# A change to a kernel

A Trainium2 kernel in raw Bass. Each change is traced through the code before it is run; then its result is given, and at the end why.

## The inputs

From the reference program:

~~~python
D_MODEL = 1024
BATCH = 1
SEQ = 256
DEPTH = 2
HEAD_DIM = 64
MLA_HEADS = 8
MLA_Q_RANK = 192
MLA_KV_RANK = 128
MLA_NOPE = 64
MLA_ROPE = 32
MLA_V = 64
ROPE_THETA = 10000.0
FOX_HEADS = 8
DSA_HEADS = 8
IDX_HEADS = 8
IDX_DIM = 32
DSA_MAX_TOPK = 256
N_BRANCH = 3
BRANCH_WIDTH = MLA_HEADS * MLA_V
D_FF = 2816
CONV_WIDTH = 3
Q_BLOCK = 128
LN_EPS = 1e-5
RMS_EPS = 1e-6
DEEPNORM_ALPHA = (2 * DEPTH) ** 0.25
DEEPNORM_BETA = (8 * DEPTH) ** -0.25
SPLIT_SIZES = (
    MLA_Q_RANK, MLA_KV_RANK, MLA_ROPE,
    FOX_HEADS * HEAD_DIM, FOX_HEADS * HEAD_DIM, FOX_HEADS * HEAD_DIM, FOX_HEADS,
    DSA_HEADS * HEAD_DIM, HEAD_DIM, HEAD_DIM,
    IDX_HEADS * IDX_DIM, IDX_DIM, IDX_HEADS,
    N_BRANCH * D_MODEL,
)
D_IN = sum(SPLIT_SIZES)
kernel_name = 'hybrid_mla_fox_dsa_deepnorm'
_drawn_inputs = setup_inputs
def setup_inputs(seed: int = 0) -> dict:
    key = jax.random.key(seed)
    ks = jax.random.split(key, 20)
    f32 = jnp.float32
    nrm = lambda k, shape, scale: jax.random.normal(k, shape, f32) * scale
    x = nrm(ks[0], (BATCH, SEQ, D_MODEL), 1.0)
    start = jax.random.randint(ks[1], (BATCH, 1), 0, 1024, dtype=jnp.int32)
    positions = start + jnp.arange(SEQ, dtype=jnp.int32)[None, :]
    w_in = nrm(ks[2], (DEPTH, D_MODEL, D_IN), D_MODEL ** -0.5)
    b_gate = nrm(ks[3], (DEPTH, N_BRANCH, D_MODEL), 0.02)
    b_forget = 1.0 + 3.0 * jax.random.uniform(ks[4], (DEPTH, FOX_HEADS), f32)
    mla_q_norm = 1.0 + nrm(ks[5], (DEPTH, MLA_Q_RANK), 0.02)
    mla_kv_norm = 1.0 + nrm(ks[6], (DEPTH, MLA_KV_RANK), 0.02)
    mla_w_uq = nrm(ks[7], (DEPTH, MLA_Q_RANK, MLA_HEADS * (MLA_NOPE + MLA_ROPE)), MLA_Q_RANK ** -0.5)
    mla_w_ukv = nrm(ks[8], (DEPTH, MLA_KV_RANK, MLA_HEADS * (MLA_NOPE + MLA_V)), MLA_KV_RANK ** -0.5)
    w_branch = nrm(ks[9], (DEPTH, N_BRANCH, BRANCH_WIDTH, D_MODEL), DEEPNORM_BETA * BRANCH_WIDTH ** -0.5)
    w_out = nrm(ks[10], (DEPTH, D_MODEL, D_MODEL), DEEPNORM_BETA * D_MODEL ** -0.5)
    ln1_g = 1.0 + nrm(ks[11], (DEPTH, D_MODEL), 0.02)
    ln1_b = nrm(ks[12], (DEPTH, D_MODEL), 0.02)
    ffn_w_up = nrm(ks[13], (DEPTH, D_MODEL, 2 * D_FF), D_MODEL ** -0.5)
    ffn_conv_w = nrm(ks[14], (DEPTH, CONV_WIDTH, D_FF), CONV_WIDTH ** -0.5)
    ffn_conv_b = nrm(ks[15], (DEPTH, D_FF), 0.02)
    ffn_w_down = nrm(ks[16], (DEPTH, D_FF, D_MODEL), DEEPNORM_BETA * D_FF ** -0.5)
    ln2_g = 1.0 + nrm(ks[17], (DEPTH, D_MODEL), 0.02)
    ln2_b = nrm(ks[18], (DEPTH, D_MODEL), 0.02)
    return {'x': x, 'positions': positions, 'w_in': w_in, 'b_gate': b_gate, 'b_forget': b_forget,
            'mla_q_norm': mla_q_norm, 'mla_kv_norm': mla_kv_norm, 'mla_w_uq': mla_w_uq, 'mla_w_ukv': mla_w_ukv,
            'w_branch': w_branch, 'w_out': w_out, 'ln1_g': ln1_g, 'ln1_b': ln1_b,
            'ffn_w_up': ffn_w_up, 'ffn_conv_w': ffn_conv_w, 'ffn_conv_b': ffn_conv_b, 'ffn_w_down': ffn_w_down,
            'ln2_g': ln2_g, 'ln2_b': ln2_b}
def setup_inputs(seed=0):
    import zlib
    import numpy as np
    out = dict(_drawn_inputs(seed))
    spreads = {}
    factors = {'b_gate': 8.0, 'mla_q_norm': 8.0, 'mla_kv_norm': 8.0, 'ffn_conv_b': 8.0}
    for name, (base, spread) in spreads.items():
        noise = np.random.default_rng([zlib.crc32(name.encode()), seed]).standard_normal(out[name].shape)
        drawn = base * np.exp(spread * noise) if base else spread * noise
        out[name] = __import__('jax').numpy.asarray(drawn.astype(out[name].dtype))
    for name, factor in factors.items():
        out[name] = (out[name] * factor).astype(out[name].dtype)
    return out
~~~

## The kernel

This version passes the check below. Parts that the changes do not touch are left out, as marked.

~~~python
from contextlib import ExitStack
import numpy as np
import concourse.bass as bass
from concourse import mybir
F32 = mybir.dt.float32
F32R = mybir.dt.float32r
BF16 = mybir.dt.bfloat16
I32 = mybir.dt.int32
ACT = mybir.ActivationFunctionType
ALU = mybir.AluOpType
AX = mybir.AxisListType
P = 128
T = 256
NT = T // P
DM = 1024
KD = DM // P
H = 8
NB = 3
HD = 64
ROPE = 32
HALF = ROPE // 2
QK = HD + ROPE
QR = 192
KVR = 128
IH, IDIM = 8, 32
# ... lines 26 to 28 left out
DEPTH = 2
# ... lines 30 to 35 left out
TOK_COLS = [(C_CQ, QR + KVR + ROPE), (C_SV, HD), (C_FL, H), (C_IW, IH)]
Z_CQ, Z_CKV, Z_KR = 0, QR, QR + KVR
Z_SV, Z_FL, Z_IW = QR + KVR + ROPE, QR + KVR + ROPE + HD, QR + KVR + ROPE + HD + H
ZW = Z_IW + IH
PANEL = 2048
A_AT, FV_AT, FQ_AT, UQ_AT, FK_AT, KEYS_AT, IQ_AT, UKV_AT, SQ_AT = 0, 2, 4, 6, 7, 9, 10, 11, 12
GATE_AT = 14
BR_AT = GATE_AT + NB * KD // 2
OUT_AT = BR_AT + 2 * NB
UP_AT = OUT_AT + 4
DOWN_AT = UP_AT + FT
DOWN_K = [4, 3, 3, 3, 3, 3, 3]
NP = DOWN_AT + 2 * len(DOWN_K)
NGATED = 4
NHI, NLO = 4, 6
# ... lines 51 to 56 left out
SLOTS = NB * H
# ... lines 58 to 64 stand in the diff
B_TOK = ((0, 1), (2, 3))
# ... lines 66 to 68 left out
B_KV = ((0, 1), (2, 3))
B_CUM = 4
B_BIAS = (4, 5)
B_INDEX = (0, 1, 2, 3)
# ... lines 73 to 79 stand in the diff
FEATURE_NO = {p: sum(n for q, n in FEATURES if q < p) for p, _ in FEATURES}
# ... lines 81 to 87 stand in the diff
    feature_product=7, features_by_act=10, features_by_dve=5,
    latent_squares=1, latent_rms=1, latents_normed=1, latents_turned=1, latents_scaled=1, latents_hi=1, latents_lo=1,
    mla_q_product=1, mla_q_ready=NT, rotations_ready=1, queries_rotated=1, rotated=1, mla_kv_product=3,
# ... lines 91 to 99 stand in the diff
    merged_lo_ready=KD,
# ... lines 101 to 103 left out
def build_program(nc, x, positions, w_in, b_gate, b_forget, q_norm, kv_norm, w_uq, w_ukv, w_branch, w_out,
                  ln1_g, ln1_b, w_up, conv_w, conv_b, w_down, ln2_g, ln2_b, out):
    ctx = ExitStack()
    with ctx:
        def sb(name, shape, dt=F32):
            return ctx.enter_context(nc.sbuf_tensor(name, shape, dt))
        def sem(name):
            return ctx.enter_context(nc.semaphore(name))
# ... lines 112 to 117 stand in the diff
        s_x_hi_ready = sem("x_hi_ready")
        s_x_lo_ready = sem("x_lo_ready")
        s_vectors_turned = sem("vectors_turned")
        s_vectors_ready = sem("vectors_ready")
# ... lines 122 to 149 left out
        s_decay_spread = sem("decay_spread")
# ... lines 151 to 157 stand in the diff
        s_gate_ready = sem("gate_ready")
        s_head_turned = sem("head_turned")
        s_head_ready = sem("head_ready")
# ... lines 161 to 166 stand in the diff
        s_turned_odd_ready = sem("turned_odd_ready")
# ... lines 168 to 185 left out
        s_hidden_hi_ready = sem("hidden_hi_ready")
# ... lines 187 to 193 stand in the diff
        s_const = ctx.enter_context(nc.semaphore("constants_ready"))
        s_setup = ctx.enter_context(nc.semaphore("setup_steps"))
# ... lines 196 to 201 stand in the diff
            return l > 0 and p in EARLY
        def turn_of(l, p):
            return l * NP + p - sum((m, q) < (l, p) for m in range(1, DEPTH) for q in EARLY)
        def slot_of(l, p, n):
            return n + p - A_AT if is_early(l, p) else turn_of(l, p) % n
# ... lines 207 to 212 left out
        ps = ctx.enter_context(nc.psum_tensor("ps", [P, 8, 512], F32))
# ... lines 214 to 217 left out
        x_tok = sb("x_tok", [P, NT, DM])
        xt_hi = sb("xt_hi", [P, KD, T], F32R)
        xt_lo = sb("xt_lo", [P, KD, T], F32R)
        ident = sb("ident", [P, P])
# ... lines 222 to 224 left out
        dist = sb("dist", [P, NT, T])
        cos = sb("cos_t", [P, NT, HALF])
        sin = sb("sin_t", [P, NT, HALF])
        ang = sb("ang", [P, NT, HALF])
        angc = sb("angc", [P, NT, HALF])
        vecs = sb("vecs", [P, P])
        vec_t = sb("vec_t", [P, P])
        bg2 = sb("bg2", [P, NB * KD])
        bfor = sb("bfor", [P, H])
        eps = sb("eps", [P, 2])
        with ExitStack() as over:
# ... lines 236 to 243 stand in the diff
        V_END = V_KN + 1
        def sized(stack):
            return lambda name, shape, dt=F32: stack.enter_context(nc.sbuf_tensor(name, shape, dt))
        with ExitStack() as att:
            sa = sized(att)
            z1 = sa("z1", [P, NT, ZW])
            gates_early = sa("gates_early", [P, SLOTS // 2, T])
            with ExitStack() as over:
                so = sized(over)
                rel_first = so("rel_first", [P, 4, T])
# ... lines 254 to 305 left out
        with ExitStack() as ffn:
# ... lines 307 to 320 left out
            scratch = sf("scratch", [P, 4])
            with ExitStack() as over:
                early_raw = over.enter_context(nc.sbuf_tensor("early_raw", [P, 2, 4 * ZW], F32))
# ... lines 324 to 329 stand in the diff
            pos_c = ss("pos_c", [P, NT])
            freq = ss("freq", [P, HALF])
            turns = ss("turns", [P, NT, HALF])
        SPAN = (slice(0, P), slice(P, 3 * P))
        ROUND = 1.5 * 2 ** 23
        TWO_PI = (6.28125, 0.0019340515136718750, float(np.float32(2 * np.pi - 6.28125 - 0.0019340515136718750)))
        PI_BELOW = 3.1415925
# ... lines 337 to 339 left out
        def panel_raw(l, p):
            return early_raw[:, p - A_AT, :] if is_early(l, p) else raw[:, slot_of(l, p, NLO), :]
        def panel_lo(l, p):
            return early_lo[:, p - A_AT, :] if is_early(l, p) else w_lo[:, slot_of(l, p, NLO), :]
        def panel_hi(l, p):
            return early_hi[:, p - A_AT, :] if is_early(l, p) else w_hi[:, slot_of(l, p, NHI), :]
# ... lines 346 to 354 left out
        def even_slot_pair(s, lag):
            i, odd = divmod(s - lag, 2)
            return [i] if not odd and 0 <= i < PAIRS else []
# ... lines 358 to 363 left out
        def keys_values(c, t):
            src = ps[:, B_KV[c][t], :].rearrange("p (h n) -> p h n", n=2 * HD)
            k = k_tok[:, t, 4 * QK * c:4 * QK * (c + 1)].rearrange("p (h n) -> p h n", n=QK)
            v = v_tok[:, t, 4 * HD * c:4 * HD * (c + 1)].rearrange("p (h n) -> p h n", n=HD)
            return k[:, :, 0:HD], src[:, :, 0:HD], v, src[:, :, HD:2 * HD]
        def proj_psum(u):
            return ps[:, B_PROJ[u % len(B_PROJ)], 0:T]
# ... lines 371 to 380 stand in the diff
        def view(flat, k, ncol, k0=0, nk=None):
            nk = k - k0 if nk is None else nk
            return flat[:, 0:k * ncol].rearrange("p (k n) -> p k n", k=k)[:, k0:k0 + nk, :]
        def halves(l, p):
# ... lines 385 to 428 left out
            if p < DOWN_AT:
# ... lines 430 to 435 stand in the diff
                    for i in range(2)]
        def panel_extents(p):
# ... lines 438 to 445 left out
            if p >= DOWN_AT:
                return [(P, slice(0, 512 * DOWN_K[(p - DOWN_AT) % len(DOWN_K)]))]
            return [(P, slice(0, PANEL))]
# ... lines 449 to 469 stand in the diff
        def _(pe):
            def product(dst, a_hi, a_lo, b_hi, b_lo, first, last):
                pe.matmul(dst, a_hi, b_hi, start=first, stop=False)
                pe.matmul(dst, a_hi, b_lo, start=False, stop=False)
                return pe.matmul(dst, a_lo, b_hi, start=False, stop=last)
            def panel(l, p, k, ncol):
                pe.wait_ge(s_weights_lo, at("weights_lo", l, p + 1))
                return view(panel_hi(l, p), k, ncol), view(panel_lo(l, p), k, ncol)
            def token_half(l, p, t, k_of, nk, ncol, lhs, dst, first, last):
                whi, wlo = view(panel_hi(l, p), nk, ncol), view(panel_lo(l, p), nk, ncol)
# ... lines 480 to 484 left out
            def by_token(l, p, k_of, nk, ncol, lhs, banks, first, last):
                pe.wait_ge(s_weights_lo, at("weights_lo", l, p + 1))
                for t in range(NT):
                    yield t, token_half(l, p, t, k_of, nk, ncol, lhs, ps[:, banks[t], 0:ncol], first, last)
            def one_token_first(l, panels, lhs, turn):
                for t in range(NT):
                    for n, (p, c, k_of, nk, first, last) in enumerate(panels):
# ... lines 492 to 498 left out
                        if t == 1:
                            ins.then_inc(s_panel_used, 1)
                        elif last:
                            ins.then_inc(s_residual_product, 1)
            def keep_clock_up(bank, n):
                for _ in range(n):
# ... lines 505 to 514 stand in the diff
                                           ident[:])
# ... lines 516 to 525 stand in the diff
            def token_panel_half(l, t, chunk, half):
                first, ncol = ((A_AT, ZW), (FV_AT, H * HD))[chunk]
                if t == 0:
                    pe.wait_ge(s_weights_lo, at("weights_lo", l, first + half + 1))
                pe.wait_ge(s_x_lo_ready, at("x_lo_ready", l, 2 * t + half + 1))
# ... lines 531 to 646 left out
            def head_operands(l, h):
                if h == 0:
                    pe.wait_ge(s_rotated, at("rotated", l, 1))
                    pe.wait_ge(s_queries_rotated, at("queries_rotated", l, 1))
                    pe.wait_ge(s_features_by_act, at("features_by_act", l, 10))
                else:
                    pe.wait_ge(s_head_ready, at("head_ready", l, h))
                for t in range(NT):
                    pe.transpose(ps[0:QK, B_QK, P * t:P * t + P], q_tok[:, t, QK * h:QK * h + QK], ident[:])
                    ins = pe.transpose(ps[0:QK, B_QK, T + P * t:T + P * t + P], k_tok[:, t, QK * h:QK * h + QK], ident[:])
                ins.then_inc(s_head_turned, 1)
# ... lines 658 to 748 left out
            def turn_up(l, f):
                pe.wait_ge(s_up_tokens_ready, at("up_tokens_ready", l, UP_BY_TOKEN + f + 1))
                for i in range(2):
                    for t in range(NT):
                        ins = pe.transpose(ps[:, B_UP[f % len(B_UP)], T * i + P * t:T * i + P * t + P],
                                           u_tok[:, t, f, P * i:P * i + P], ident[:])
                ins.then_inc(s_up_turned, 1)
# ... lines 756 to 774 stand in the diff
# ... lines 775 to 798 left out
# ... lines 799 to 806 stand in the diff
                        scores(l, i)
                    for i in even_slot_pair(s, LAG_T):
# ... lines 809 to 840 left out
        def _(act):
            def split_hi(l, p):
                if l == DEPTH:
                    return
                act.wait_ge(loaded[slot_of(l, p, NLO)], loaded_count(l, p))
                if used_before(l, p, NHI):
                    act.wait_ge(s_panel_used, used_before(l, p, NHI))
                for n, cols in panel_extents(p):
                    ins = act.activation(panel_hi(l, p)[0:n, cols], panel_raw(l, p)[0:n, cols], ACT.Copy)
                ins.then_inc(s_weights_hi, 1)
# ... lines 851 to 894 left out
            def head_out(l, h):
                act.wait_ge(s_head_turned, at("head_turned", l, h + 1))
                if h >= 2:
                    act.wait_ge(s_scores_ready, at("scores_ready", l, 4 + h // 2))
                act.activation(qks[0:QK, h % 2, :, :], ps[0:QK, B_QK, :].rearrange("p (a t) -> p a t", a=2),
                               ACT.Copy).then_inc(s_head_ready, 1)
# ... lines 901 to 940 left out
            def load_vectors(l):
# ... lines 942 to 950 left out
                ):
                    act.dma_start(dst, src).then_inc(s_vecs, 16)
            def load_norm(l, g, b):
# ... lines 954 to 982 stand in the diff
# ... lines 983 to 1017 left out
                    if p == FV_AT + 1:
                        act.wait_ge(s_forget_logits_ready, at("forget_logits_ready", l, 1))
                        act.activation(fe[:], fe[:], ACT.Exp)
                        act.drain()
                        act.activation(fl[:], fe[:], ACT.Ln, bias=1.0).then_inc(s_forget_logs_ready, 1)
                features_out(l, SQ_AT + 1)
# ... lines 1024 to 1031 stand in the diff
                        softmax_exp(l, i, 0)
# ... lines 1033 to 1045 stand in the diff
                split_hi(l, OUT_AT + 1)
# ... lines 1047 to 1097 left out
                if l < DEPTH - 1:
# ... lines 1099 to 1106 stand in the diff
                dve.wait_ge(s_weights_hi, at("weights_hi", l, p + 1))
                for n, cols in panel_extents(p):
                    ins = dve.tensor_tensor(panel_lo(l, p)[0:n, cols], panel_raw(l, p)[0:n, cols],
                                            panel_hi(l, p)[0:n, cols].bitcast(F32), ALU.subtract)
                ins.then_inc(s_weights_lo, 1)
            def x_lo(l, j, t, half):
                dve.wait_ge(s_x_hi_ready, at("x_hi_ready", l, 4 * j + 2 * t + half + 1))
                dst, src = x_half(t, half)
# ... lines 1115 to 1175 left out
            def rotate_keys(l):
# ... lines 1177 to 1180 left out
                dve.tensor_copy(kt[:, :, :, HD:QK],
                                kr[:, :, None, :].broadcast_to([P, NT, H, ROPE])).then_inc(s_rotated, 1)
            def forget_logits(l):
                dve.drain()
                dve.tensor_tensor(fx[:], z1[:, :, Z_FL:Z_FL + H], bfor[:, None, :].broadcast_to([P, NT, H]), ALU.add)
                dve.drain()
                dve.scalar_tensor_tensor(fe[:], fx[:], -1.0, fx[:], ALU.mult, ALU.min).then_inc(s_forget_logits_ready, 1)
# ... lines 1188 to 1210 stand in the diff
                dve.match_replace(ixw[:, SPAN[t]], top8[:], ixw[:, SPAN[t]], TAKEN)
            def selection(l):
                dve.drain()
                dve.tensor_scalar(selm[:], ixw[:], (LOWEST + TAKEN) / 2, MASKED, ALU.is_gt, ALU.mult)
                dve.drain()
                dve.tensor_tensor(selm[:], selm[:], mask3[:], ALU.add)
            def row_least(l, i):
                b, j = divmod(i, 4)
                dve.wait_ge(s_scores_ready, at("scores_ready", l, i + 1))
                if i >= 2:
# ... lines 1221 to 1228 stand in the diff
                        src, dst = ps[:, B_S[a], SPAN[t]], prob[:, i % 2, a, SPAN[t]]
                        if b == DSA:
                            dve.scalar_tensor_tensor(dst, dist[:, t, 0:P * (t + 1)], 2.0 ** -(8 * (h + 1) / H), src,
                                                     ALU.mult, ALU.add)
                    if b == DSA:
                        dve.drain()
                    for t in range(NT):
                        src, dst = ps[:, B_S[a], SPAN[t]], prob[:, i % 2, a, SPAN[t]]
                        if b == DSA:
                            src = dst
                        if b == FOX:
                            more = decay_first[:, h, :] if t == 0 else decay[:, h, :]
                        else:
                            more = (None, mask3, selm)[b][:, SPAN[t]]
# ... lines 1243 to 1256 stand in the diff
            def outputs_lo(l, i):
                dve.wait_ge(s_outputs_hi_ready, at("outputs_hi_ready", l, i + 1))
                hi, lo = outputs(i)
                dve.tensor_tensor(lo, ps[:, B_O, 0:T], hi.bitcast(F32),
                                  ALU.subtract).then_inc(s_outputs_lo_ready, 1)
            def merge(l, q, tiles=range(4)):
                n, c = divmod(q, 2)
                if q == 0 and 0 in tiles:
                    dve.wait_ge(s_gate_ready, at("gate_ready", l, SLOTS))
                for jj in tiles:
                    u, gate = KD * n + 4 * c + jj, KD * W_BRANCH[n] + 4 * c + jj
                    if jj == 3:
                        dve.wait_ge(s_panel_used, at("panel_used", l, BR_AT + q + 1))
                    else:
                        dve.wait_ge(s_proj_product, at("proj_product", l, 3 * q + jj + 1))
                    if u >= KD + NGATED:
                        dve.wait_ge(s_merged_added, at("merged_added", l, u - KD - NGATED + 1))
                    dst = merged[:, u, :] if n == 0 else gated[:, u % NGATED, :]
                    dve.scalar_tensor_tensor(dst, gate_at(gate), 1.0, proj_psum(u), ALU.add,
                                             ALU.mult).then_inc(s_proj_gated, 1)
# ... lines 1277 to 1319 left out
            def hidden(l, f, buf, first):
# ... lines 1321 to 1323 left out
                dve.tensor_tensor(hf[:, buf, :], ge[:, buf, :], ps[:, B_UP[f % len(B_UP)], T:2 * T], ALU.mult).then_inc(s_hidden_ready, 1)
            def hidden_lo(l, f, buf):
# ... lines 1326 to 1331 stand in the diff
            dve.drain()
# ... lines 1333 to 1373 stand in the diff
                    if p in (FK_AT, FK_AT + 1):
                        fox_keys(l, p)
                    if p == KEYS_AT:
# ... lines 1377 to 1383 stand in the diff
                    if p == 1:
# ... lines 1385 to 1402 left out
                        log_forget(l)
# ... lines 1404 to 1430 stand in the diff
                merged_lo(l, 1)
                split_lo(l, OUT_AT + 1)
# ... lines 1433 to 1484 left out
        def _(pool):
# ... lines 1486 to 1492 left out
            pool.tensor_copy(ident_b[:], ident[:]).then_inc(s_const, 1)
# ... lines 1494 to 1496 left out
                                         pattern=[[-1, P]], channel_multiplier=1)
# ... lines 1498 to 1518 stand in the diff
                        pool.wait_ge(s_merged_added, at("merged_added", l, u - 2 * KD + 1))
                    pool.tensor_tensor(merged[:, u % KD, :], merged[:, u % KD, :], gated[:, u % NGATED, :],
                                       ALU.add).then_inc(s_merged_added, 1)
# ... lines 1522 to 1533 left out
~~~

## The check

Each version is built for the chip and then run in the instruction-level simulator with its race detector on. The run must end, and the outputs must be finite and agree with the reference within bounds. A version can fail by a data race, a semaphore race, a deadlock, NaN or inf, wrong values, a read of memory that it has not written, or a refusal by the build. The simulator fills memory that was never written with NaN and refuses most reads of bytes that still belong to an earlier tile.

## Change 1, to the kernel above

~~~diff
--- before.py
+++ after.py
@@ -58,7 +58,7 @@
 PAIRS = SLOTS // 2
 FOX, MLA, DSA = 0, 1, 2
 W_BRANCH = (1, 0, 2)
-LAG_S, LAG_E, LAG_T, LAG_V = 2, 3, 4, 5
+LAG_S, LAG_E, LAG_T, LAG_V = 1, 2, 3, 4
 LAST_SLOT = 2 * (PAIRS - 1) + LAG_V
 HEAD_ROWS = (HD, QK, HD)
 B_S, B_PT, B_GATE, B_O, B_QK = (0, 1), (2, 3), (4, 5), 6, 7
@@ -73,7 +73,7 @@
 B_PROJ = (4, 5, 7)
 B_R = ((2, 3), (0, 1))
 B_X = ((4, 5), (6, 7))
-B_VEC = 3
+B_VEC = (4, 3)
 B_UP = (6, 7, 4, 5)
 B_UP_TOK = (2, 0, 4)
 FEATURES = ((FQ_AT, 2), (FQ_AT + 1, 2), (FK_AT, 2), (FK_AT + 1, 2), (KEYS_AT, 1), (IQ_AT, 2), (SQ_AT, 2), (SQ_AT + 1, 2))
@@ -81,7 +81,7 @@
 FEATURE_TILES = sum(n for _, n in FEATURES)
 BY_DVE = {FK_AT, FK_AT + 1, KEYS_AT}
 PER = dict(
-    weights_hi=NP, weights_lo=NP, panel_used=NP,
+    weights_hi=NP, weights_lo=NP, panel_used=NP, first_hi=1, first_lo=1,
     x_ready_0=4, x_ready_1=4, x_turned=4 * NT, x_hi_ready=4 * NT, x_lo_ready=4 * NT,
     vectors_turned=1, vectors_ready=1, gate_bias_ready=1,
     tokens_product=2, tokens_even_ready=2, tokens_odd_ready=2,
@@ -91,9 +91,9 @@
     mla_kv_even_ready=2, mla_kv_odd_ready=2,
     forget_logits_ready=1, forget_logs_ready=1, log_forgets_ready=1, decay_product=1, decay_ready=1,
     decay_turned=4, decay_spread=4, decay_masked=1,
-    index_product=NT, index_relu_ready=NT, index_head_added=NT, index_masked=NT, selection_ready=1,
+    index_product=NT, index_relu_ready=NT, index_masked=NT, selection_ready=1,
     gate_product=SLOTS // 2, gate_ready=SLOTS, head_turned=H, head_ready=H,
-    scores_ready=PAIRS, maxima_ready=SLOTS, probs_ready=SLOTS, probs_normed=SLOTS,
+    scores_ready=PAIRS, maxima_ready=SLOTS, probs_ready=SLOTS, sums_inverted=PAIRS, probs_normed=SLOTS,
     probs_turned=SLOTS, turned_even_ready=PAIRS, turned_odd_ready=PAIRS,
     pair_output=PAIRS, outputs_hi_ready=PAIRS, outputs_lo_ready=PAIRS,
     proj_product=NB * KD * 3 // 4, proj_gated=NB * KD, merged_added=(NB - 1) * KD, merged_hi_ready=KD,
@@ -112,6 +112,8 @@
         s_weights_hi = sem("weights_hi")
         s_weights_lo = sem("weights_lo")
         s_panel_used = sem("panel_used")
+        s_first_hi = sem("first_hi")
+        s_first_lo = sem("first_lo")
         s_x_ready_0 = sem("x_ready_0")
         s_x_ready_1 = sem("x_ready_1")
         s_x_turned = sem("x_turned")
@@ -151,7 +153,6 @@
         s_decay_masked = sem("decay_masked")
         s_index_product = sem("index_product")
         s_index_relu_ready = sem("index_relu_ready")
-        s_index_head_added = sem("index_head_added")
         s_index_masked = sem("index_masked")
         s_selection_ready = sem("selection_ready")
         s_gate_product = sem("gate_product")
@@ -161,6 +162,7 @@
         s_scores_ready = sem("scores_ready")
         s_maxima_ready = sem("maxima_ready")
         s_probs_ready = sem("probs_ready")
+        s_sums_inverted = sem("sums_inverted")
         s_probs_normed = sem("probs_normed")
         s_probs_turned = sem("probs_turned")
         s_turned_even_ready = sem("turned_even_ready")
@@ -187,7 +189,8 @@
         s_hidden_lo_ready = sem("hidden_lo_ready")
         loaded = [ctx.enter_context(nc.semaphore(f"w_loaded{i}")) for i in range(NLO + len(EARLY))]
         s_in = ctx.enter_context(nc.semaphore("inputs_loaded"))
-        s_x_in = [ctx.enter_context(nc.semaphore(f"x_loaded{t}")) for t in range(NT)]
+        s_first_in = ctx.enter_context(nc.semaphore("first_half_loaded"))
+        s_x_in = [ctx.enter_context(nc.semaphore(f"x_loaded{t}")) for t in range(NT + 1)]
         s_vecs = ctx.enter_context(nc.semaphore("vectors_loaded"))
         s_gb = ctx.enter_context(nc.semaphore("norm_vectors_loaded"))
         s_keys_copied = ctx.enter_context(nc.semaphore("keys_copied"))
@@ -196,6 +199,8 @@
         s_out = ctx.enter_context(nc.semaphore("outputs_stored"))
         def at(name, l, count):
             return l * PER[name] + count
+        def normed(l, j, half):
+            return 4 * l + 2 * j + half - 1
         def later(l, p, n):
             return divmod(l * NP + p + n, NP)
         def is_early(l, p):
@@ -236,8 +241,6 @@
             early_hi = over.enter_context(nc.sbuf_tensor("early_hi", [P, 2, PANEL], F32R))
         ot_hi = sb("ot_hi", [P, 8, T], F32R)
         ot_lo = sb("ot_lo", [P, 8, T], F32R)
-        waited = sb("waited", [P, NT + 1])
-        taken = sb("taken", [P, NT + PAIRS])
         V_CW, V_CB, V_BG = 0, 3 * FT, 4 * FT
         V_QN = V_BG + NB * KD
         V_KN = V_QN + 2
@@ -324,6 +327,7 @@
             early_lo = sf("early_lo", [P, 2, 4 * ZW], F32R)
         with ExitStack() as start:
             ss = sized(start)
+            ss("under_tokens", [P, NT, ZW])
             pos_row = ss("pos_row", [P, T], I32)
             pos_col = ss("pos_col", [P, NT], I32)
             pos_f = ss("pos_f", [P, T])
@@ -371,10 +375,12 @@
         def feature_psum(p, i):
             return ps[:, B_FEAT[(FEATURE_NO[p] + i) % 2], 0:T]
         inv_freq = (np.float32(THETA) ** (-np.arange(HALF, dtype=np.float32) / np.float32(HALF))).astype(np.float32)
-        def loads(p):
-            return 2 if p != KEYS_AT and p not in (A_AT, A_AT + 1) else 3 if p == KEYS_AT else 2 + len(TOK_COLS) - 1
+        def loads(l, p):
+            if p in (A_AT, A_AT + 1):
+                return len(TOK_COLS) + (1 if (l, p) != (0, 0) else 0)
+            return 3 if p == KEYS_AT else 2
         def loaded_count(l, p):
-            return 16 * sum(loads(g % NP) for g in range(l * NP + p + 1)
+            return 16 * sum(loads(*divmod(g, NP)) for g in range(l * NP + p + 1)
                             if slot_of(*divmod(g, NP), NLO) == slot_of(l, p, NLO))
         def weight_rows(w, l, r0, nr, c0, ncol):
             return w[bass.ds(l, 1), r0:r0 + nr, c0:c0 + ncol].rearrange("a (k p) n -> p (a k) n", p=P)
@@ -430,6 +436,13 @@
                 return up_halves(l, s, p - UP_AT)
             c, g = divmod(p - DOWN_AT, len(DOWN_K))
             return cut(w_down, P * sum(DOWN_K[:g]), DOWN_K[g], 512 * c, 512)
+        def first_panel(half):
+            panel, rows, to = view(panel_raw(0, A_AT), 4, ZW), 256 * half, 0
+            pieces = []
+            for c, n in TOK_COLS:
+                pieces.append((panel[:, 2 * half:2 * half + 2, to:to + n], weight_rows(w_in, 0, rows, 256, c, n)))
+                to += n
+            return pieces
         def up_halves(l, s, f):
             return [(view(s, KD, 2 * P)[:, :, P * i:P * i + P],
                      w_up[bass.ds(l, 1), :, bass.ds(f * P + DFF * i, P)].rearrange("a (k p) n -> p (a k) n", p=P))
@@ -449,21 +462,27 @@
         block = ctx.enter_context(nc.Block())
         @block.sync
         def _(sp):
-            for t in range(NT):
-                sp.dma_start(x_tok[:, t, :], x[0, P * t:P * t + P, :]).then_inc(s_x_in[t], 16)
+            for half in range(2):
+                cols = slice(512 * half, 512 * half + 512)
+                sp.dma_start(x_tok[:, 0, cols], x[0, 0:P, cols]).then_inc(s_x_in[half], 16)
+            for dst, src in first_panel(0)[:2]:
+                sp.dma_start(dst, src).then_inc(s_first_in, 16)
+            for dst, src in first_panel(1):
+                sp.dma_start(dst, src).then_inc(loaded[slot_of(0, 0, NLO)], 16)
+            sp.dma_start(x_tok[:, 1, :], x[0, P:2 * P, :]).then_inc(s_x_in[2], 16)
             for l in range(DEPTH):
                 for p in range(NP):
                     if used_before(l, p, NLO):
                         sp.wait_ge(s_panel_used, used_before(l, p, NLO))
-                    for dst, src in halves(l, p):
+                    for dst, src in halves(l, p) if (l, p) != (0, 0) else []:
                         sp.dma_start(dst, src).then_inc(loaded[slot_of(l, p, NLO)], 16)
             for t in range(NT):
                 for half in range(2):
                     cols = slice(512 * half, 512 * half + 512)
                     if t == 0:
-                        sp.wait_ge(s_x_ready_0, DEPTH * PER["x_ready_0"] + half + 1)
+                        sp.wait_ge(s_x_ready_0, normed(DEPTH, 0, half))
                     else:
-                        sp.wait_ge(s_x_ready_1, DEPTH * PER["x_ready_1"] + half + 1)
+                        sp.wait_ge(s_x_ready_1, normed(DEPTH, 0, half))
                     sp.dma_start(out[0, P * t:P * t + P, cols], x_tok[:, t, cols]).then_inc(s_out, 16)
             sp.wait_ge(s_out, 16 * 2 * NT)
         @block.tensor
@@ -505,10 +524,12 @@
                     pe.matmul(ps[:, bank, 0:P], ident_b[:], ident_b[:], start=True, stop=True)
             def turn_x(l, j, t):
                 for half in range(2):
-                    if t == 0:
-                        pe.wait_ge(s_x_ready_0, at("x_ready_0", l, 2 * j + half + 1))
+                    if l == 0 and j == 0:
+                        pe.wait_ge(s_x_in[2 * t if t else half], 16)
+                    elif t == 0:
+                        pe.wait_ge(s_x_ready_0, normed(l, j, half))
                     else:
-                        pe.wait_ge(s_x_ready_1, at("x_ready_1", l, 2 * j + half + 1))
+                        pe.wait_ge(s_x_ready_1, normed(l, j, half))
                     for k in range(KD // 2):
                         kk = KD // 2 * half + k
                         ins = pe.transpose(ps[:, B_X[t][half], P * k:P * k + P], x_tok[:, t, P * kk:P * kk + P],
@@ -516,10 +537,27 @@
                     ins.then_inc(s_x_turned, 1)
             def turn_vectors(l):
                 pe.wait_ge(s_vecs, 16 * N_VECS * (l + 1))
-                pe.transpose(ps[:, B_VEC, 0:P], vecs[:], ident[:]).then_inc(s_vectors_turned, 1)
+                pe.transpose(ps[:, B_VEC[l], 0:P], vecs[:], ident[:]).then_inc(s_vectors_turned, 1)
+            def first_token_panel():
+                whi, wlo = view(panel_hi(0, A_AT), 4, ZW), view(panel_lo(0, A_AT), 4, ZW)
+                for t in range(NT):
+                    if t == 1:
+                        turn_x(0, 0, 1)
+                    pe.wait_ge(s_x_lo_ready, 2 * t + 1)
+                    for k in range(4):
+                        if t == 0 and k == 0:
+                            pe.wait_ge(s_first_lo, 1)
+                        if t == 0 and k == 2:
+                            pe.wait_ge(s_weights_lo, 1)
+                        tok = slice(P * t, P * t + P)
+                        ins = product(ps[:, B_TOK[0][t], 0:ZW], xt_hi[:, k, tok], xt_lo[:, k, tok], whi[:, k, :], wlo[:, k, :],
+                                      k == 0, False)
+                ins.then_inc(s_panel_used, 1)
             def token_panel(l, chunk, half):
-                at, ncol = ((A_AT, ZW), (FV_AT, H * HD))[chunk]
-                for t, ins in by_token(l, at + half, 4 * half, 4, ncol, (xt_hi, xt_lo), B_TOK[chunk], half == 0, half == 1):
+                if chunk == 0:
+                    pe.wait_ge(s_x_lo_ready, at("x_lo_ready", l, 4))
+                first, ncol = ((A_AT, ZW), (FV_AT, H * HD))[chunk]
+                for t, ins in by_token(l, first + half, 4 * half, 4, ncol, (xt_hi, xt_lo), B_TOK[chunk], half == 0, half == 1):
                     if half == 1 and t == 0:
                         ins.then_inc(s_tokens_product, 1)
                 ins.then_inc(s_panel_used, 1)
@@ -756,19 +794,15 @@
             pe.wait_ge(s_const, N_CONST)
             for l in range(DEPTH):
                 if l == 0:
-                    before = {0: 48, 1: 24}
-                    for t in range(NT):
-                        keep_clock_up(B_X[1][1], before[t])
-                        turn_x(l, 0, t)
-                    keep_clock_up(2, 8)
-                    pe.wait_ge(s_x_lo_ready, at("x_lo_ready", l, 3))
-                    token_panel(l, 0, 0)
+                    keep_clock_up(B_X[1][1], 20)
+                    turn_x(l, 0, 0)
+                    keep_clock_up(B_X[1][1], 24)
+                    first_token_panel()
+                    token_panel(l, 0, 1)
+                    token_panel(l, 1, 0)
                     turn_vectors(l)
-                    pe.wait_ge(s_x_lo_ready, at("x_lo_ready", l, 4))
-                    token_panel(l, 0, 1)
+                    token_panel(l, 1, 1)
                     pe.wait_ge(s_vectors_ready, at("vectors_ready", l, 1))
-                    token_panel(l, 1, 0)
-                    token_panel(l, 1, 1)
                 else:
                     token_panel_half(l, 0, 0, 0)
                     turn_vectors(l)
@@ -799,8 +833,8 @@
                 for s in range(LAST_SLOT + 1):
                     if s < SLOTS:
                         gate_tile(l, s)
-                    if H <= s < 2 * H:
-                        head_operands(l, s - H)
+                    if H - 1 <= s < 2 * H - 1:
+                        head_operands(l, s - H + 1)
                     if SLOTS <= s:
                         branch_panel(l, s - SLOTS, (0, 1))
                     for i in even_slot_pair(s, LAG_S):
@@ -954,29 +988,36 @@
                 one = bass.ds(l, 1)
                 act.dma_start(ln_g[:], g[one].rearrange("a d -> (a d)").partition_broadcast(P)).then_inc(s_gb, 16)
                 act.dma_start(ln_b[:], b[one].rearrange("a d -> (a d)").partition_broadcast(P)).then_inc(s_gb, 16)
+            for dst, src in first_panel(0)[2:]:
+                act.dma_start(dst, src).then_inc(s_first_in, 16)
             act.dma_start(pos_row[:], positions.partition_broadcast(P)).then_inc(s_in, 16)
             act.dma_start(pos_col[:], positions.rearrange("a (t p) -> p (a t)", p=P),
                           allow_slow_non_contiguous=True).then_inc(s_in, 16)
             act.wait_ge(s_setup, 1)
-            act.wait_ge(s_x_in[0], 16)
-            for i in range(2):
-                act.activation(scratch[:, i:i + 1], eps[:, 0:1], ACT.Copy).then_inc(s_x_ready_0, 1)
-            act.wait_ge(s_x_in[1], 16)
-            for i in range(2, 4):
-                act.activation(scratch[:, i:i + 1], eps[:, 0:1], ACT.Copy).then_inc(s_x_ready_1, 1)
+            act.activation(scratch[:, 0:1], eps[:, 0:1], ACT.Copy)
             for l in range(DEPTH):
                 if l == 0:
                     x_hi(l, 0, 0)
-                    split_hi(l, 0)
+                    for half in range(2):
+                        cols = slice(2 * ZW * half, 2 * ZW * half + 2 * ZW)
+                        if half == 0:
+                            act.wait_ge(s_first_in, 16 * len(TOK_COLS))
+                        else:
+                            act.wait_ge(loaded[slot_of(0, 0, NLO)], loaded_count(0, 0))
+                        ins = act.activation(panel_hi(0, 0)[:, cols], panel_raw(0, 0)[:, cols], ACT.Copy)
+                        if half == 0:
+                            ins.then_inc(s_first_hi, 1)
+                        else:
+                            ins.then_inc(s_weights_hi, 1)
                     x_hi(l, 0, 1)
+                    split_hi(l, 1)
                     load_vectors(l)
-                    split_hi(l, 1)
                 for p in range(GATE_AT):
                     if l == 0 or p >= 2:
                         split_hi(*later(l, p, 2))
-                    if p == 0:
+                    if p == (FV_AT if l == 0 else 0):
                         act.wait_ge(s_vectors_turned, at("vectors_turned", l, 1))
-                        act.activation(vec_t[:], ps[:, B_VEC, 0:P], ACT.Copy).then_inc(s_vectors_ready, 1)
+                        act.activation(vec_t[:], ps[:, B_VEC[l], 0:P], ACT.Copy).then_inc(s_vectors_ready, 1)
                     if p in (A_AT + 1, FV_AT + 1):
                         tokens_out(l, p // 2)
                     if p in (FQ_AT, FQ_AT + 1, IQ_AT, SQ_AT):
@@ -1024,8 +1065,6 @@
                 index_relu(l, 1)
                 act.wait_ge(s_gate_bias_ready, at("gate_bias_ready", l, 1))
                 for s in range(LAST_SLOT + 1):
-                    if s % 2 == 0 and s < SLOTS:
-                        split_hi(l, GATE_AT + s // 2 + 2)
                     for i in even_slot_pair(s, LAG_T + 1):
                         probs_odd_out(l, i)
                     for i in even_slot_pair(s, LAG_E):
@@ -1033,13 +1072,16 @@
                         softmax_exp(l, i, 1)
                     for i in even_slot_pair(s, LAG_V + 1):
                         outputs_hi(l, i)
+                    if s % 2 == 1 and s < SLOTS:
+                        split_hi(l, GATE_AT + s // 2 + 2)
                     if s < SLOTS:
                         gate(l, s)
-                    if H <= s < 2 * H:
-                        head_out(l, s - H)
+                    if H - 1 <= s < 2 * H - 1:
+                        head_out(l, s - H + 1)
                     if SLOTS <= s:
                         split_hi(l, BR_AT + s - SLOTS + 2)
                 outputs_hi(l, PAIRS - 1)
+                split_hi(l, BR_AT + 5)
                 split_hi(l, OUT_AT)
                 merged_hi(l, 0)
                 merged_hi(l, 1)
@@ -1099,8 +1141,6 @@
                     x_hi(l + 1, 0, 1)
         @block.vector
         def _(dve):
-            def take_wait(n):
-                dve.memset(taken[:, n:n + 1], 0.0)
             def split_lo(l, p):
                 if l == DEPTH:
                     return
@@ -1188,23 +1228,10 @@
             def log_forget(l):
                 dve.wait_ge(s_forget_logs_ready, at("forget_logs_ready", l, 1))
                 dve.scalar_tensor_tensor(fx[:], fx[:], 0.0, fl[:], ALU.min, ALU.subtract).then_inc(s_log_forgets_ready, 1)
-            def index_scores(l, t):
-                dve.wait_ge(s_index_relu_ready, at("index_relu_ready", l, t + 1))
-                rel, keys = (rel_first, rel_second)[t], P * (t + 1)
-                for h in range(IH):
-                    w = z1[:, t, Z_IW + h:Z_IW + h + 1]
-                    r = rel[:, h % 4, keys * (h // 4):keys * (h // 4) + keys]
-                    if h == 0:
-                        ins = dve.tensor_scalar(ix[:, SPAN[t]], r, w, None, ALU.mult)
-                    else:
-                        dve.drain()
-                        ins = dve.scalar_tensor_tensor(ix[:, SPAN[t]], r, w, ix[:, SPAN[t]], ALU.mult, ALU.add)
-                ins.then_inc(s_index_head_added, 1)
             def take_eight(l, n):
                 t = n // (TOPK // 8)
                 if n % (TOPK // 8) == 0:
                     dve.wait_ge(s_index_masked, at("index_masked", l, t + 1))
-                    take_wait(t)
                 dve.drain()
                 dve.max(top8[:], ixw[:, SPAN[t]])
                 dve.drain()
@@ -1221,8 +1248,6 @@
                     dve.wait_ge(s_probs_turned, at("probs_turned", l, 2 * i - 2))
                 if i == 0:
                     dve.wait_ge(s_decay_masked, at("decay_masked", l, 1))
-                if b != DSA:
-                    take_wait(NT + i)
                 for a in range(2):
                     h = 2 * j + a
                     for t in range(NT):
@@ -1243,14 +1268,9 @@
                         ins = dve.tensor_tensor_reduce(dst, src, more, 1.0, 3.0e38, ALU.add, ALU.min,
                                                        accum_out=least[:, i % 2, a, t:t + 1])
                     ins.then_inc(s_maxima_ready, 1)
-            def normalise(l, i, a):
-                dve.wait_ge(s_probs_ready, at("probs_ready", l, 2 * i + a + 1))
-                dve.reciprocal(rinv[:, i % 2, a, :], rsum[:, i % 2, a, :])
-                dve.drain()
-                for t in range(NT):
-                    p = prob[:, i % 2, a, SPAN[t]]
-                    ins = dve.tensor_scalar(p, p, rinv[:, i % 2, a, t:t + 1], None, ALU.mult)
-                ins.then_inc(s_probs_normed, 1)
+            def invert_sums(l, i):
+                dve.wait_ge(s_probs_ready, at("probs_ready", l, 2 * i + 2))
+                dve.reciprocal(rinv[:, i % 2, :, :], rsum[:, i % 2, :, :]).then_inc(s_sums_inverted, 1)
             def probs_even_out(l, i):
                 dve.wait_ge(s_probs_turned, at("probs_turned", l, 2 * i + 1))
                 dve.tensor_copy(pts[:, 0, :], ps[:, B_PT[0], 0:3 * P]).then_inc(s_turned_even_ready, 1)
@@ -1326,6 +1346,31 @@
                 dve.wait_ge(s_hidden_hi_ready, at("hidden_hi_ready", l, f + 1))
                 dve.tensor_tensor(tile_at(ht_lo, f), hf[:, buf, :], tile_at(ht_hi, f).bitcast(F32),
                                       ALU.subtract).then_inc(s_hidden_lo_ready, 1)
+            def positions_turned():
+                dve.wait_ge(s_in, 32)
+                dve.tensor_copy(pos_f[:], pos_row[:])
+                dve.tensor_copy(pos_c[:], pos_col[:])
+                dve.drain()
+                for t in range(NT):
+                    dve.tensor_scalar(dist[:, t, :], pos_f[:], pos_c[:, t:t + 1], None, ALU.subtract)
+                    dve.tensor_scalar(ang[:, t, :], freq[:], pos_c[:, t:t + 1], None, ALU.mult)
+                dve.drain()
+                dve.scalar_tensor_tensor(dist[:], dist[:], -1.0, dist[:], ALU.mult, ALU.max)
+                dve.tensor_scalar(turns[:], ang[:], 1.0 / (2 * np.pi), ROUND, ALU.mult, ALU.add)
+                dve.drain()
+                dve.tensor_scalar(turns[:], turns[:], -ROUND, None, ALU.add)
+                dve.drain()
+                for part in TWO_PI:
+                    dve.scalar_tensor_tensor(ang[:], turns[:], -part, ang[:], ALU.mult, ALU.add)
+                    dve.drain()
+                dve.tensor_scalar(angc[:], ang[:], np.pi / 2, None, ALU.add)
+                dve.drain()
+                dve.tensor_scalar(turns[:], angc[:], np.pi, -2 * np.pi, ALU.is_gt, ALU.mult)
+                dve.drain()
+                dve.tensor_tensor(angc[:], angc[:], turns[:], ALU.add)
+                dve.drain()
+                dve.tensor_scalar(ang[:], ang[:], PI_BELOW, -PI_BELOW, ALU.min, ALU.max)
+                dve.tensor_scalar(angc[:], angc[:], PI_BELOW, -PI_BELOW, ALU.min, ALU.max).then_inc(s_setup, 1)
             dve.memset(eps[:, 0:1], LN_EPS)
             dve.memset(eps[:, 1:2], RMS_EPS)
             dve.memset(vecs[:], 0.0)
@@ -1333,41 +1378,30 @@
             dve.memset(freq[:, 0:1], float(inv_freq[0])).then_inc(s_setup, 1)
             for j in range(1, HALF):
                 dve.memset(freq[:, j:j + 1], float(inv_freq[j]))
-            dve.wait_ge(s_in, 32)
-            dve.tensor_copy(pos_f[:], pos_row[:])
-            dve.tensor_copy(pos_c[:], pos_col[:])
-            dve.drain()
-            for t in range(NT):
-                dve.tensor_scalar(dist[:, t, :], pos_f[:], pos_c[:, t:t + 1], None, ALU.subtract)
-                dve.tensor_scalar(ang[:, t, :], freq[:], pos_c[:, t:t + 1], None, ALU.mult)
-            dve.drain()
-            dve.scalar_tensor_tensor(dist[:], dist[:], -1.0, dist[:], ALU.mult, ALU.max)
-            dve.tensor_scalar(turns[:], ang[:], 1.0 / (2 * np.pi), ROUND, ALU.mult, ALU.add)
-            dve.drain()
-            dve.tensor_scalar(turns[:], turns[:], -ROUND, None, ALU.add)
-            dve.drain()
-            for part in TWO_PI:
-                dve.scalar_tensor_tensor(ang[:], turns[:], -part, ang[:], ALU.mult, ALU.add)
-                dve.drain()
-            dve.tensor_scalar(angc[:], ang[:], np.pi / 2, None, ALU.add)
-            dve.drain()
-            dve.tensor_scalar(turns[:], angc[:], np.pi, -2 * np.pi, ALU.is_gt, ALU.mult)
-            dve.drain()
-            dve.tensor_tensor(angc[:], angc[:], turns[:], ALU.add)
-            dve.drain()
-            dve.tensor_scalar(ang[:], ang[:], PI_BELOW, -PI_BELOW, ALU.min, ALU.max)
-            dve.tensor_scalar(angc[:], angc[:], PI_BELOW, -PI_BELOW, ALU.min, ALU.max).then_inc(s_setup, 1)
             dve.wait_ge(s_const, N_CONST)
             for l in range(DEPTH):
                 if l == 0:
                     x_lo(l, 0, 0, 0)
                     x_lo(l, 0, 0, 1)
+                    for half in range(2):
+                        cols = slice(2 * ZW * half, 2 * ZW * half + 2 * ZW)
+                        if half == 0:
+                            dve.wait_ge(s_first_hi, 1)
+                        else:
+                            dve.wait_ge(s_weights_hi, 1)
+                        ins = dve.tensor_tensor(panel_lo(0, 0)[:, cols], panel_raw(0, 0)[:, cols],
+                                                panel_hi(0, 0)[:, cols].bitcast(F32), ALU.subtract)
+                        if half == 0:
+                            ins.then_inc(s_first_lo, 1)
+                        else:
+                            ins.then_inc(s_weights_lo, 1)
                     x_lo(l, 0, 1, 0)
-                    split_lo(l, 0)
                     x_lo(l, 0, 1, 1)
                     split_lo(l, 1)
+                    split_lo(l, 2)
+                    positions_turned()
                 for p in range(GATE_AT):
-                    if l == 0 or p >= 2:
+                    if p >= (1 if l == 0 else 2):
                         split_lo(*later(l, p, 2))
                     if p in (A_AT + 1, FV_AT + 1):
                         tokens_out(l, p // 2)
@@ -1377,7 +1411,7 @@
                         shared_keys(l)
                     if p == UQ_AT + 1:
                         rotate_queries(l)
-                    if p == 0:
+                    if p == FV_AT + 1:
                         dve.wait_ge(s_vectors_ready, at("vectors_ready", l, 1))
                         dve.tensor_scalar(bg2[:], vec_t[:, V_BG:V_BG + NB * KD], 0.5, None,
                                           ALU.mult).then_inc(s_gate_bias_ready, 1)
@@ -1404,27 +1438,26 @@
                     if p == FK_AT + 1:
                         rotate_keys(l)
                 for s in range(LAST_SLOT + 1):
-                    if s % 2 == 0 and s < SLOTS:
-                        split_lo(l, GATE_AT + s // 2 + 2)
-                    for i in even_slot_pair(s, LAG_E):
-                        row_least(l, i)
                     for i in even_slot_pair(s, LAG_T + 1):
                         probs_even_out(l, i)
                     for i in even_slot_pair(s, LAG_E):
-                        normalise(l, i, 0)
-                        normalise(l, i, 1)
+                        row_least(l, i)
+                    for i in even_slot_pair(s, LAG_E + 1):
+                        invert_sums(l, i)
                     for i in even_slot_pair(s, LAG_V + 1):
                         outputs_lo(l, i)
-                    if s < NT:
-                        index_scores(l, s)
+                    if SLOTS <= s:
+                        merge(l, s - SLOTS)
+                        split_lo(l, BR_AT + s - SLOTS + 2)
+                    if s % 2 == 1 and s < SLOTS:
+                        split_lo(l, GATE_AT + s // 2 + 2)
                     if 2 <= s < 18:
                         take_eight(l, s - 2)
-                    if s == 18:
+                    if s == 17:
                         selection(l)
-                    if SLOTS <= s:
-                        split_lo(l, BR_AT + s - SLOTS + 2)
-                        merge(l, s - SLOTS)
                 outputs_lo(l, PAIRS - 1)
+                merge(l, 3)
+                split_lo(l, BR_AT + 5)
                 split_lo(l, OUT_AT)
                 merge(l, 4)
                 merged_lo(l, 0)
@@ -1498,21 +1531,37 @@
             ins.then_inc(s_const, 1)
             pool.affine_select(out=tri[:, 0:P], in_=tri[:, 0:P], compare_op=ALU.is_ge, fill=0.0, base=0,
                                pattern=[[1, P]], channel_multiplier=-1).then_inc(s_const, 1)
-            def take_wait(n):
-                pool.tensor_tensor(waited[:, n:n + 1], eps[:, 0:1], eps[:, 0:1], ALU.mult)
             pool.wait_ge(s_const, N_CONST)
             pool.wait_ge(s_setup, 1)
             for l in range(DEPTH):
                 pool.wait_ge(s_decay_spread, at("decay_spread", l, 4))
-                take_wait(NT)
                 causal = dict(compare_op=ALU.is_ge, fill=MASKED, base=0, pattern=[[0, H], [-1, P]], channel_multiplier=1)
                 pool.affine_select(out=decay_first[:], in_=decay[:, :, 0:P], **causal)
                 pool.affine_select(out=decay[:, :, P:T], in_=decay[:, :, P:T], **causal).then_inc(s_decay_masked, 1)
                 for t in range(NT):
-                    pool.wait_ge(s_index_head_added, at("index_head_added", l, t + 1))
-                    take_wait(t)
+                    pool.wait_ge(s_index_relu_ready, at("index_relu_ready", l, t + 1))
+                    rel, keys = (rel_first, rel_second)[t], P * (t + 1)
+                    for h in range(IH):
+                        w = z1[:, t, Z_IW + h:Z_IW + h + 1]
+                        r = rel[:, h % 4, keys * (h // 4):keys * (h // 4) + keys]
+                        if h == 0:
+                            pool.tensor_scalar(ix[:, SPAN[t]], r, w, 1.0, ALU.mult, ALU.mult)
+                        else:
+                            pool.tensor_scalar(r, r, w, 1.0, ALU.mult, ALU.mult)
+                    for h in range(1, IH):
+                        r = rel[:, h % 4, keys * (h // 4):keys * (h // 4) + keys]
+                        pool.drain()
+                        pool.tensor_tensor(ix[:, SPAN[t]], ix[:, SPAN[t]], r, ALU.add)
+                    pool.drain()
                     pool.affine_select(out=ixw[:, SPAN[t]], in_=ix[:, SPAN[t]], compare_op=ALU.is_ge, fill=LOWEST,
                                        base=P * t, pattern=[[-1, P * (t + 1)]], channel_multiplier=1).then_inc(s_index_masked, 1)
+                for i in range(PAIRS):
+                    pool.wait_ge(s_sums_inverted, at("sums_inverted", l, i + 1))
+                    for a in range(2):
+                        for t in range(NT):
+                            p = prob[:, i % 2, a, SPAN[t]]
+                            ins = pool.tensor_scalar(p, p, rinv[:, i % 2, a, t:t + 1], 1.0, ALU.mult, ALU.mult)
+                        ins.then_inc(s_probs_normed, 1)
                 for u in range(KD, NB * KD):
                     pool.wait_ge(s_proj_gated, at("proj_gated", l, u + 1))
                     if u >= 2 * KD:
~~~

### Trace

1. Hunks in order.
- `LAG_S, LAG_E, LAG_T, LAG_V` become 1, 2, 3, 4, so `LAST_SLOT` goes from 27 to 26.
- `B_VEC` becomes (4, 3), one bank per layer.
- Semaphores `first_hi`, `first_lo`, `sums_inverted`, `first_half_loaded` and a third `x_loaded` are added; `index_head_added` goes.
- `normed` replaces `at` for the x_ready waits. `waited`, `taken` and every `take_wait` go. `under_tokens` is placed under the start buffers.
- `loads(l, p)` counts 4 pieces for panel (0, 0). `first_panel` builds them by halves; sync and ScalarE issue them.
- PE: `turn_x` waits on DMAs in layer 0; `first_token_panel` is new; heads move one slot earlier.
- ScalarE: split halves for panel 0, vector copy at `FV_AT`, splits on odd slots.
- VectorE: index sums and probability scaling move to GpSimd; `positions_turned` moves later; `merge(l, 3)` follows the loop.

2. Does the x_ready count match? Two ScalarE increments per semaphore are dropped. Old: 4l + 2j + half + 1; minus 2 gives 4l + 2j + half - 1, which is `normed`. For l=0, j=1: 1, 2. For l=1, j=0: 3, 4. The final store waits for 7, 8. In layer 0, j=0, `s_x_in[2 * t if t else half]` picks 0, 1 for t=0 and 2 for t=1, matching the sync DMAs. The counts agree.

3. Panel 0 loading. `TOK_COLS` has 4 entries. `s_first_in` gets two from sync and two from ScalarE: 64, and the wait is `16 * len(TOK_COLS)` = 64, the whole total. `loaded[0]` gets four from `first_panel(1)`: 64, and `loads(0, 0)` = 4 gives `loaded_count` 64. Other A panels give 5, as the old formula 2 + 4 - 1. Half 0 fills k 0..1 with rows 0..255, half 1 fills k 2..3 with rows 256..511; the copied columns are 0:2*ZW and 2*ZW:4*ZW. Panel (0, 6) reuses this slot only after `panel_used` 1. Nothing is shared by two waits.

4. The start as the engines run it. PE turns x t=0 (banks 4, 5), then waits x_lo 1, `first_lo` 1, and at k=2 `weights_lo` 1. ScalarE does `x_hi(0,0,0)`, both panel halves, then `x_hi` for t=1. VectorE does both x_lo of t=0, both panel halves, then x_lo 3 and 4. PE turns t=1 after its t=0 products and waits x_lo 3, which is t=1 half 0, just the k 0..3 it reads. No engine waits behind its own future work. `token_panel(l, 0, 1)` waits x_lo 4 and `weights_lo` 2; its first flag is false, so it adds onto banks 0 and 1, each opened at k == 0.

5. Can anything still read bank 4 when `turn_vectors(0)` writes it? x t=0 half 0 was read by ScalarE and then VectorE, whose first x_lo increment PE has waited for. The write comes after `token_panel(l, 1, 0)`, in banks 2 and 3. ScalarE copies at p = 2; PE waits `vectors_ready` after `token_panel(l, 1, 1)`, which writes banks 2 and 3, and before its other later printed work. PE reaches the transpose with `weights_lo` 3: `split_lo(l, 2)` sits before `positions_turned`, and `split_hi` of panel 2 is at ScalarE p=0. The fourth split comes at p=1 on both. Layer 1 keeps bank 3. VectorE first takes `vectors_ready` at p=3; whatever reads `vec_t` in the left-out p == 1 lines cannot be seen.

6. `positions_turned` now runs while ScalarE may execute `tokens_out(0,0)` into `z1`. Do they share bytes? `under_tokens` has exactly the shape of `z1`, so the position buffers lie beyond it, over `gates_early`, which belongs to a later phase. `freq` and `turns` add about 200 bytes. The `eps` read by ScalarE is covered by `s_setup` 1.

7. The softmax pipeline by slot, pair i: scores 2i+1, row minimum and exp 2i+2, inversion and turning 2i+3, evacuation and output 2i+4, hi/lo outputs 2i+5.
- i=0: slots 1, 2, 3, 4, 5. Middle i=5: 11, 12, 13, 14, 15. Last i=11: 23, 24, 25, 26, then after the loop, as `outputs_hi(l, PAIRS - 1)` and `outputs_lo` have it.
- In even slots VectorE now does `probs_even_out` before `row_least`; the former needs a PE turn one slot back. No cycle.
- `prob[i % 2]` is rewritten only after `probs_turned` 2i-2. That also orders the GpSimd read of `rinv` for pair i-2 before `invert_sums(i)`.
- ScalarE's exp writes `prob` and `rsum`; VectorE waits `probs_ready` 2i+2, inverts, increments; GpSimd waits that count. Both the scale and the data are ordered.

8. Heads. Head h at slot h+7. Pair 4 scores at slot 9 need heads 0, 1, copied at 7 and 8. Head 2 at slot 9 waits `scores_ready` 5, which PE issues in slot 9 after `head_operands(2)`, itself waiting only `head_ready` 2. Head 4 at slot 11 waits 6, pair 5 at 11. The last, head 7, is at 14 for pair 7 at 15. It runs through.

9. GpSimd index sums. Each head is multiplied into `r` (head 0 into `ix`), and a `pool.drain()` stands before each add and before `affine_select`. The Trainium skill's GPSIMD page warns about reads of partitions another core wrote; here every operand keeps its own partitions. All operands are SBUF, the scalar is [P, 1] with 1.0 second, and rounding equals the old multiply-then-add. `take_eight` waits `index_masked`, 1 at slot 2 and 2 at slot 10. Selection at slot 17 follows n=15 and precedes the first DSA minimum at 18.

10. `rel_first` lies in an overlay, and its reader is now GpSimd, not VectorE. Could VectorE write the overlaid bytes at slot 2? `row_least(0)` waits only `decay_masked`, which precedes the index work. What is laid over `rel_first` stands in left-out lines, so a race there is possible but unshown.

11. Removed `take_wait`: each was a dummy write between a wait and `max`, `affine_select` or a fused reduce. The wait itself remains, except GpSimd's on `index_head_added`, which goes with its semaphore; in `take_eight` a drain follows it. No printed rule forbids the others, and the data order does not depend on the dummy.

12. Weight splits: odd slot s = 2k+1 splits GATE_AT+k+2, which needs panel GATE_AT+k-2 used, finished at slot 2k-3. k=0 gives GATE_AT+2, used at slot 4. k=11 gives BR_AT+1. Slots 24..26 give BR_AT+2..4, then +5 after the loop. `merge(q)` before `split_lo(BR_AT + q + 2)` needs only panel BR_AT+q, split two steps earlier. `merge(l, 3)` waits `merged_added` from GpSimd, whose last scaling follows the inversion in slot 25. No cycle.

13. PE's loop now calls `branch_panel` only for q = 0, 1, 2. Who issues q = 3? The lines after the loop are left out and unchanged; if they start at a literal 4, `merge(l, 3)` hangs; if they start from `LAST_SLOT`, it is covered. The page does not decide it.

14. Weighing. No printed line gives a fault. The riskiest new access is GpSimd's in-place scaling of `prob`, closed by `pool.wait_ge(s_sums_inverted, ...)` and `probs_normed`. The remaining risks are the unseen PE tail (hang) and the overlay of `rel_first` (race). The forecast is a pass, with moderate confidence.

Verdict before the run: it passes the check (chance of passing: 66 in 100).

### Result

The version passed the check. It also gave the right result on a Trainium2 chip.

## Why change 1 passed

A near version failed with a semaphore race:

~~~text
SemaphoreRace: PE (I-527) waits for semaphore $188 x_loaded0 >= 16, which can be met by SP (I-52) (incremented it to 16) and also by SP (I-53) (incremented it to 32): on hardware the wait may pass after either.
~~~

From that version to this one:

~~~diff
--- before.py
+++ after.py
@@ -191,5 +191,5 @@
         s_in = ctx.enter_context(nc.semaphore("inputs_loaded"))
         s_first_in = ctx.enter_context(nc.semaphore("first_half_loaded"))
-        s_x_in = [ctx.enter_context(nc.semaphore(f"x_loaded{t}")) for t in range(NT)]
+        s_x_in = [ctx.enter_context(nc.semaphore(f"x_loaded{t}")) for t in range(NT + 1)]
         s_vecs = ctx.enter_context(nc.semaphore("vectors_loaded"))
         s_gb = ctx.enter_context(nc.semaphore("norm_vectors_loaded"))
@@ -328,4 +328,5 @@
         with ExitStack() as start:
             ss = sized(start)
+            ss("under_tokens", [P, NT, ZW])
             pos_row = ss("pos_row", [P, T], I32)
             pos_col = ss("pos_col", [P, NT], I32)
@@ -464,10 +465,10 @@
             for half in range(2):
                 cols = slice(512 * half, 512 * half + 512)
-                sp.dma_start(x_tok[:, 0, cols], x[0, 0:P, cols]).then_inc(s_x_in[0], 16)
+                sp.dma_start(x_tok[:, 0, cols], x[0, 0:P, cols]).then_inc(s_x_in[half], 16)
             for dst, src in first_panel(0)[:2]:
                 sp.dma_start(dst, src).then_inc(s_first_in, 16)
             for dst, src in first_panel(1):
                 sp.dma_start(dst, src).then_inc(loaded[slot_of(0, 0, NLO)], 16)
-            sp.dma_start(x_tok[:, 1, :], x[0, P:2 * P, :]).then_inc(s_x_in[1], 16)
+            sp.dma_start(x_tok[:, 1, :], x[0, P:2 * P, :]).then_inc(s_x_in[2], 16)
             for l in range(DEPTH):
                 for p in range(NP):
@@ -525,5 +526,5 @@
                 for half in range(2):
                     if l == 0 and j == 0:
-                        pe.wait_ge(s_x_in[t], 16 if t else 16 * (half + 1))
+                        pe.wait_ge(s_x_in[2 * t if t else half], 16)
                     elif t == 0:
                         pe.wait_ge(s_x_ready_0, normed(l, j, half))
~~~

The weakest place is the start: the PE now turns `x_tok` straight after its DMAs, and token tile 0 arrives as two transfers. The near version put both on `s_x_in[0]` and waited for `16 * (half + 1)`. The message names that pair: the PE's wait for `x_loaded0 >= 16` can be met by SP I-52 or by SP I-53. SP issues the halves in order, but the Trainium skill's DMA page says that completion is not FIFO and that two DMAs in flight on one semaphore can fill each other's count. So 16 did not prove that columns 0 to 511 had landed.

Here `.then_inc(s_x_in[half], 16)` gives each half its own semaphore, tile 1 uses `s_x_in[2]`, and `pe.wait_ge(s_x_in[2 * t if t else half], 16)` takes indices 0, 1, 2, 2. Each wait asks for everything its semaphore ever receives.

The first weight panel keeps the same rule. The four DMAs of `first_panel(0)`, two from SP and two from ScalarE, share `s_first_in`, but the only wait is for all 64. `loaded[0]` receives 64 from the second half, and the next loads into that slot follow a wait on `s_panel_used`. The deciding rule comes from the message and the skill's DMA page. That `under_tokens` was needed is not run.

The trace in hindsight. The forecast was right. Steps 2 and 3 decided it: the indices 0, 1, 2 and the whole totals of 64 recount correctly. Step 2 only matched indices, however, and never asked why two halves need two semaphores, which is the risk the near version exposes. Two steps are worded too widely. Step 3 says that nothing is shared by two waits, but `loaded[0]` is also waited on for later panels in that slot; the wait on `s_panel_used` before their loads is what keeps the counts apart. Step 10 says that `row_least(0)` waits only for `decay_masked`, but it first waits on `s_scores_ready`. Neither slip changes the forecast. Step 6 took the position buffers to lie over `gates_early`, though the order of the allocations around them is partly left out. Step 10 left open a race over `rel_first`, and step 13 a hang if no PE code issues branch panel 3. Both rested on left-out lines; the passing check reports neither, and the chip run finished with the right result.

To carry over. When one load is split so that its consumer can start on the first part, check that each partial wait has a semaphore of its own, or that every increment which a wait on a shared semaphore does not count is ordered after that wait or after the increments that it counts.
